# A change to a kernel

A Trainium2 kernel in Tile. Each change is traced through the code before it is run; then its result is given, and at the end why.

## The inputs

From the reference program:

~~~python
D_MODEL = 1024
BATCH = 1
SEQ = 1024
DEPTH = 2
GRID_W = 64
CTX_LEN = 256
N_HEADS = 8
N_KV_HEADS = 2
HEAD_DIM = D_MODEL // N_HEADS
Q_PER_KV = N_HEADS // N_KV_HEADS
ROPE_THETA = 10000.0
Q_BLOCK = 128
CONV_WIDTH = D_MODEL // 2
CONV_TAPS = 3
SGU_WIDTH = D_MODEL // 2
SGU_GROUPS = 8
SGU_GROUP_DIM = SGU_WIDTH // SGU_GROUPS
CHUNK = 128
MIX_IN = 3 * CONV_WIDTH + 2 * SGU_WIDTH
MIX_OUT = CONV_WIDTH + SGU_WIDTH
FFN_HIDDEN = -(-8 * D_MODEL // (3 * 256)) * 256
ALPHA = (2.0 * DEPTH) ** 0.25
BETA = (8.0 * DEPTH) ** -0.25
N_EVEN = (DEPTH + 1) // 2
N_ODD = DEPTH // 2
LN_EPS = 1e-5
RMS_EPS = 1e-6
kernel_name = "hybrid_conv_sgu_gqa_prefix_deepnorm"
_drawn_inputs = setup_inputs
def setup_inputs(seed: int = 0) -> dict:
    key = jax.random.key(seed)
    ks = jax.random.split(key, 21)
    f32 = jnp.float32
    nrm = lambda k, shape, s: jax.random.normal(k, shape, f32) * s
    D = D_MODEL
    return {
        "x": nrm(ks[0], (BATCH, SEQ, D), 1.0),
        "c": nrm(ks[1], (BATCH, D), 1.0),
        "ctx": nrm(ks[2], (BATCH, CTX_LEN, D), 1.0),
        "c_ctx": nrm(ks[3], (D,), 1.0),
        "ada_w": nrm(ks[4], (DEPTH, D, 6 * D), 0.5 * D ** -0.5),
        "ada_b": nrm(ks[5], (DEPTH, 6 * D), 0.01),
        "ln_g": 1.0 + nrm(ks[6], (DEPTH, 2, D), 0.05),
        "ln_b": nrm(ks[7], (DEPTH, 2, D), 0.01),
        "ffn_w_in": nrm(ks[8], (DEPTH, D, 2 * FFN_HIDDEN), D ** -0.5),
        "ffn_w_out": nrm(ks[9], (DEPTH, FFN_HIDDEN, D), BETA * FFN_HIDDEN ** -0.5),
        "mix_w_in": nrm(ks[10], (N_EVEN, D, MIX_IN), D ** -0.5),
        "conv_w": nrm(ks[11], (N_EVEN, CONV_TAPS, CONV_WIDTH), CONV_TAPS ** -0.5),
        "sgu_ln_g": 1.0 + nrm(ks[12], (N_EVEN, SGU_WIDTH), 0.05),
        "sgu_ln_b": nrm(ks[13], (N_EVEN, SGU_WIDTH), 0.01),
        "sgu_w": nrm(ks[14], (N_EVEN, SGU_GROUPS, CHUNK, CHUNK), CHUNK ** -0.5),
        "sgu_b": 1.0 + nrm(ks[15], (N_EVEN, SGU_GROUPS, CHUNK), 0.01),
        "mix_w_out": nrm(ks[16], (N_EVEN, MIX_OUT, D), BETA * MIX_OUT ** -0.5),
        "attn_w_qkv": nrm(ks[17], (N_ODD, D, (N_HEADS + 2 * N_KV_HEADS) * HEAD_DIM), D ** -0.5),
        "q_norm_g": 1.0 + nrm(ks[18], (N_ODD, HEAD_DIM), 0.05),
        "k_norm_g": 1.0 + nrm(ks[19], (N_ODD, HEAD_DIM), 0.05),
        "attn_w_out": nrm(ks[20], (N_ODD, N_HEADS * HEAD_DIM, D), BETA * (N_HEADS * HEAD_DIM) ** -0.5),
    }
def setup_inputs(seed=0):
    import zlib
    import numpy as np
    out = dict(_drawn_inputs(seed))
    spreads = {}
    factors = {'ctx': 8.0,
     'c_ctx': 8.0,
     'ada_b': 8.0,
     'ln_b': 2.796,
     'sgu_ln_g': 8.0,
     'sgu_ln_b': 8.0,
     'sgu_b': 8.0,
     'q_norm_g': 8.0,
     'k_norm_g': 8.0}
    for name, (base, spread) in spreads.items():
        noise = np.random.default_rng([zlib.crc32(name.encode()), seed]).standard_normal(out[name].shape)
        drawn = base * np.exp(spread * noise) if base else spread * noise
        out[name] = __import__('jax').numpy.asarray(drawn.astype(out[name].dtype))
    for name, factor in factors.items():
        out[name] = (out[name] * factor).astype(out[name].dtype)
    return out
~~~

## The kernel

This version passes the check below.

~~~python
from contextlib import ExitStack
import concourse.bass as bass
import concourse.tile as tile
from concourse import mybir
from concourse.masks import make_identity
from concourse._compat import with_exitstack
F32 = mybir.dt.float32
F32R = mybir.dt.float32r
AF = mybir.ActivationFunctionType
ALU = mybir.AluOpType
AX = mybir.AxisListType
P = 128
D = 1024
KD = 8
SEQ = 1024
CTX = 256
HID = 2816
NJ = 22
ALPHA = 4.0 ** 0.25
LN_EPS = 1e-5
RMS_EPS = 1e-6
SCALE = 128.0 ** -0.5
@with_exitstack
def hybrid_kernel(ctx: ExitStack, tc: tile.TileContext, A, out):
    nc = tc.nc
    PS = bass.MemoryType.PSUM
    NU = 61
    LASTK = 3
    CF = False
    ENG = [nc.gpsimd]
    const = ctx.enter_context(tc.tile_pool(name="const", bufs=1))
    small = ctx.enter_context(tc.tile_pool(name="small", bufs=2))
    tp = ctx.enter_context(tc.tile_pool(name="tp", bufs=3))
    up = ctx.enter_context(tc.tile_pool(name="up", bufs=NU))
    dp = ctx.enter_context(tc.tile_pool(name="dp", bufs=1, space=bass.MemoryType.DRAM))
    bpA = tc.tile_pool(name="bpA", bufs=3)
    bp = bpA.__enter__()
    wpA = tc.tile_pool(name="wpA", bufs=4)
    wp = wpA.__enter__()
    def U(shape, dt):
        return up.tile(shape, dt, tag="u", name="u")
    def T():
        return tp.tile([P, 512], F32, tag="tt", name="tt", bufs=3)
    def M2(shape):
        return tp.tile(shape, F32, tag="m2", name="m2", bufs=5)
    def after(inst, deps):
        for d in deps:
            tc.add_manual_dep(
                inst.ins, d.ins.name,
                mybir.DependencyInfo(mybir.DependencyClass.NoSync, mybir.DependencyReason.DATA),
                reason="phase order")
    ident = const.tile([P, P], F32, name="ident")
    make_identity(nc, ident)
    mhalf = const.tile([P, 4], F32, name="mhalf")
    nc.vector.memset(mhalf, -0.5)
    cc = const.tile([P, KD, 2], F32, name="cc")
    nc.sync.dma_start(out=cc, in_=A["cc"])
    sc = const.tile([P, KD, 2], F32, name="sc")
    nc.scalar.activation(sc, cc, AF.Silu)
    mrow = dp.tile([2, 2, 6, D], F32, name="mrow")
    def prep(src, gate=None, lo_eng=None):
        wf = wp.tile([P, 1024], F32, tag="wf", name="wf", bufs=4)
        nc.sync.dma_start(out=wf, in_=src)
        if gate is not None:
            nc.vector.tensor_tensor(out=wf, in0=wf, in1=gate, op=ALU.mult)
        hi = wp.tile([P, 1024], F32R, tag="hi", name="hi", bufs=4)
        nc.scalar.copy(hi, wf)
        lo = wp.tile([P, 1024], F32R, tag="lo", name="lo", bufs=4)
        (lo_eng or nc.vector).tensor_tensor(out=lo, in0=wf, in1=hi.bitcast(F32), op=ALU.subtract)
        return hi, lo
    def mm3(ps, s, m, first, last):
        nc.tensor.matmul(ps, s[0], m[0], start=first, stop=False)
        nc.tensor.matmul(ps, s[0], m[1], start=False, stop=False)
        return nc.tensor.matmul(ps, s[1], m[0], start=False, stop=last)
    def bg_ada():
        todo = [(0, 2, (0, 1)), (0, 3, (0, 1)), (0, 4, (0, 1)), (0, 5, (0, 1)),
                (1, 0, (0, 1)), (1, 1, (0, 1)), (1, 2, (0,)), (1, 3, (0,)), (1, 4, (0,)), (1, 5, (0,))]
        for l, ch, vecs in todo:
            for hf in range(2):
                c0 = ch * D + hf * 512
                ac = bp.tile([P, 2, 512], F32, tag="big", name="ac")
                i1 = nc.gpsimd.memset(ac, 0.0)
                if "start" in marks:
                    after(i1, [marks["start"]])
                for v in vecs:
                    nc.sync.dma_start(out=ac[0:1, v, :], in_=A["ada_b"][l:l + 1, c0:c0 + 512])
                for kp in range(4):
                    aw = bp.tile([P, 2, 512], F32, tag="big", name="aw")
                    i1 = nc.sync.dma_start(
                        out=aw, in_=A["ada_w"][l, kp * 256:(kp + 1) * 256, c0:c0 + 512].rearrange("(a p) n -> p a n", p=P))
                    if "start" in marks:
                        after(i1, [marks["start"]])
                    for a in range(2):
                        for v in vecs:
                            nc.vector.scalar_tensor_tensor(
                                out=ac[:, v, :], in0=aw[:, a, :], scalar=sc[:, kp * 2 + a, v:v + 1],
                                in1=ac[:, v, :], op0=ALU.mult, op1=ALU.add)
                    yield
                rd = bp.tile([P, 2, 512], F32, tag="big", name="rd")
                for v in vecs:
                    nc.gpsimd.partition_all_reduce(rd[:, v, :], ac[:, v, :], P, bass.bass_isa.ReduceOp.add)
                    nc.sync.dma_start(out=mrow[v:v + 1, l, ch, hf * 512:(hf + 1) * 512], in_=rd[0:1, v, :])
                yield
                marks.pop("start", None)
            done.add((l, ch))
        while True:
            yield
    marks = {}
    done = set()
    bg = bg_ada()
    def need(l, ch):
        while (l, ch) not in done:
            next(bg)
    def step(n=1):
        for _ in range(n):
            next(bg)
    def cols(v, l, ch):
        need(l, ch)
        t = const.tile([P, KD], F32, name=f"col{v}{l}{ch}")
        nc.sync.dma_start(out=t, in_=mrow[v, l, ch].rearrange("(k p) -> p k", p=P))
        return t
    def mod_cols(v, l, sub, ln):
        sh, s1 = cols(v, l, 3 * sub), cols(v, l, 3 * sub + 1)
        g, b = lnc[:, ln[0], ln[1], 0, :], lnc[:, ln[0], ln[1], 1, :]
        s = const.tile([P, KD], F32, name=f"ms{v}{l}{sub}")
        o = const.tile([P, KD], F32, name=f"mo{v}{l}{sub}")
        nc.vector.tensor_scalar(out=s1, in0=s1, scalar1=1.0, scalar2=None, op0=ALU.add)
        nc.vector.tensor_tensor(out=s, in0=s1, in1=g, op=ALU.mult)
        nc.vector.tensor_tensor(out=o, in0=s1, in1=b, op=ALU.mult)
        nc.vector.tensor_tensor(out=o, in0=o, in1=sh, op=ALU.add)
        return s, o
    def gate_bc(v, l, ch):
        need(l, ch)
        t = tp.tile([P, D], F32, tag="gate", name="gate", bufs=1)
        nc.sync.dma_start(out=t, in_=mrow[v:v + 1, l, ch, :].partition_broadcast(P))
        return t
    def split_mod(src, s, o, hi, lo, f_act=False):
        n = hi.shape[-1]
        nc.scalar.activation(hi, src, AF.Identity, bias=o, scale=s)
        f = T()
        if f_act:
            nc.scalar.activation(f[:, :n], src, AF.Identity, bias=o, scale=s)
        else:
            nc.vector.tensor_scalar(out=f[:, :n], in0=src, scalar1=s, scalar2=o, op0=ALU.mult, op1=ALU.add)
        return nc.vector.tensor_tensor(out=lo, in0=f[:, :n], in1=hi.bitcast(F32), op=ALU.subtract)
    def split(src, hi, lo):
        nc.scalar.copy(hi, src)
        return nc.vector.tensor_tensor(out=lo, in0=src, in1=hi.bitcast(F32), op=ALU.subtract)
    def ln_norm(a, act=False):
        st = small.tile([P, 2, 6], F32, tag="st", name="st")
        for h in range(2):
            nc.vector.bn_stats(out=st[:, h, :], in_=a[h])
        mv = small.tile([P, 2], F32, tag="mv", name="mv")
        nc.vector.bn_aggr(out=mv, in_=st)
        ve = small.tile([P, 1], F32, tag="ve", name="ve")
        nc.vector.tensor_scalar(out=ve, in0=mv[:, 1:2], scalar1=LN_EPS, scalar2=None, op0=ALU.add)
        rs = small.tile([P, 1], F32, tag="rs", name="rs")
        marks["pow"] = nc.gpsimd.tensor_tensor(out=rs, in0=ve, in1=mhalf[:, 0:1], op=ALU.pow)
        if act:
            nb = small.tile([P, 1], F32, tag="nb", name="nb")
            nc.vector.tensor_scalar(out=nb, in0=mv[:, 0:1], scalar1=rs[:, 0:1], scalar2=-1.0, op0=ALU.mult, op1=ALU.mult)
        for h in range(2):
            if act:
                nc.scalar.activation(a[h], a[h], AF.Identity, bias=nb, scale=rs[:, 0:1])
            else:
                nc.vector.tensor_scalar(out=a[h], in0=a[h], scalar1=mv[:, 0:1], scalar2=rs[:, 0:1],
                                        op0=ALU.subtract, op1=ALU.mult)
    def ln_row(nm, l, i, h, scale=True):
        t = M2([P, 512])
        nc.sync.dma_start(out=t, in_=A[nm][l, i:i + 1, h * 512:(h + 1) * 512].partition_broadcast(P))
        if scale:
            nc.gpsimd.tensor_scalar(out=t, in0=t, scalar1=ALPHA, scalar2=1.0, op0=ALU.mult, op1=ALU.mult)
        return t
    def resid(tiles, l, i, engs, then=None):
        for h in range(2):
            g, b = ln_row("ln_g", l, i, h), ln_row("ln_b", l, i, h)
            for t, a in enumerate(tiles):
                eng = engs[t % len(engs)]
                i1 = eng.tensor_tensor(out=a[h], in0=a[h], in1=g, op=ALU.mult)
                eng.tensor_tensor(out=a[h], in0=a[h], in1=b, op=ALU.add)
                if eng is nc.gpsimd:
                    after(i1, [marks["pow"]])
                if then is not None:
                    then(t, h)
    deferred = []
    def run_deferred():
        while deferred:
            deferred.pop(0)()
    def ln_mod(pp, acc, so):
        n = len(acc) * P
        res = []
        for k in range(KD):
            ps = pp.tile([P, 512], F32, tag="tr", name="tr", bufs=2)
            for i, a in enumerate(acc):
                nc.tensor.transpose(ps[:, i * P:(i + 1) * P], a[k // 4][:, (k % 4) * P:(k % 4 + 1) * P], ident)
            if n == 512:
                hi, lo = U([P, 512], F32R), U([P, 512], F32R)
            else:
                t = U([P, 2, n], F32R)
                hi, lo = t[:, 0, :], t[:, 1, :]
            split_mod(ps[:, :n], so[0][:, k:k + 1], so[1][:, k:k + 1], hi, lo, True)
            res.append((hi, lo))
        return res
    def out_block(pp, acts, ws, acc, groups, xres=None, xscale=1.0):
        K = len(ws)
        for g in groups:
            nt = acts[g][0][0].shape[-1] // P
            for i in range(nt):
                t = g * 4 + i
                if xres is not None:
                    acc[t] = [U([P, 512], F32), U([P, 512], F32)]
                for h in range(2):
                    ps = pp.tile([P, 512], F32, tag="mm", name="mm", bufs=6)
                    for k in range(K):
                        a = acts[g][k]
                        mm3(ps, (a[0][:, i * P:(i + 1) * P], a[1][:, i * P:(i + 1) * P]),
                            (ws[k][0][:, h * 512:(h + 1) * 512], ws[k][1][:, h * 512:(h + 1) * 512]),
                            k == 0, k == K - 1)
                    if xres is not None:
                        xr = M2([P, 512])
                        nc.sync.dma_start(out=xr, in_=xres[t * P:(t + 1) * P, h * 512:(h + 1) * 512])
                        nc.vector.scalar_tensor_tensor(out=acc[t][h], in0=xr, scalar=xscale, in1=ps,
                                                       op0=ALU.mult, op1=ALU.add)
                    else:
                        nc.vector.tensor_tensor(out=acc[t][h], in0=acc[t][h], in1=ps, op=ALU.add)
    def in_tile(pp, w, hT, g):
        ps = pp.tile([P, 512], F32, tag="mm", name="mm", bufs=6)
        n = hT[g][0][0].shape[-1]
        for k in range(KD):
            sl = slice(k * P, (k + 1) * P)
            mm3(ps[:, :n], (w[0][:, sl], w[1][:, sl]), hT[g][k], k == 0, k == KD - 1)
        return ps[:, :n]
    def act_pair(n):
        if n == 512:
            return U([P, 512], F32R), U([P, 512], F32R)
        t = U([P, 2, n], F32R)
        return t[:, 0, :], t[:, 1, :]
    def mixer(pp, hT, v, xsrc, acc, wv=None, hook=None):
        groups = list(range(len(hT)))
        n = hT[0][0][0].shape[-1]
        T_ = n * len(groups)
        nt = T_ // P
        wv = wv or [prep(A["w_v"][i]) for i in range(4)]
        vn = []
        pvs = {}
        if v == 0:
            pvs = {t: pp.tile([P, 512], F32, tag="mm", name="mm", bufs=6) for t in range(4)}
            for k in range(KD):
                ks = slice((k % 2) * 512, (k % 2) * 512 + 512)
                hk, w = hT[0][k], wv[k // 2]
                for t in range(4):
                    mm3(pvs[t], (hk[0][:, t * P:t * P + P], hk[1][:, t * P:t * P + P]), (w[0][:, ks], w[1][:, ks]),
                        k == 0, k == KD - 1)
        for t in range(nt):
            ps = pvs.get(t)
            if ps is None:
                ps = pp.tile([P, 512], F32, tag="mm", name="mm", bufs=6)
                g, c = divmod(t * P, n)
                for k in range(KD):
                    a, w = hT[g][k], wv[k // 2]
                    ks = slice((k % 2) * 512, (k % 2) * 512 + 512)
                    mm3(ps, (a[0][:, c:c + P], a[1][:, c:c + P]), (w[0][:, ks], w[1][:, ks]), k == 0, k == KD - 1)
            y = U([P, 512], F32)
            nc.scalar.activation(y, ps, AF.Gelu)
            st = small.tile([P, 6], F32, tag="st1", name="st1")
            nc.vector.bn_stats(out=st, in_=y)
            mv = small.tile([P, 2], F32, tag="mv", name="mv")
            nc.vector.bn_aggr(out=mv, in_=st)
            ve = small.tile([P, 1], F32, tag="ve", name="ve")
            nc.vector.tensor_scalar(out=ve, in0=mv[:, 1:2], scalar1=LN_EPS, scalar2=None, op0=ALU.add)
            rs = small.tile([P, 1], F32, tag="rs", name="rs")
            marks["pow"] = nc.gpsimd.tensor_tensor(out=rs, in0=ve, in1=mhalf[:, 0:1], op=ALU.pow)
            nc.vector.tensor_scalar(out=y, in0=y, scalar1=mv[:, 0:1], scalar2=rs[:, 0:1], op0=ALU.subtract, op1=ALU.mult)
            vn.append(y)
            step(3 if v == 0 and t >= 4 else 0)
        run_deferred()
        last = None
        npg = n // P
        acts = {g: [] for g in groups}
        def sgu(m):
            w = prep(A["w_m"][12 + m])
            wb = M2([P, 3, P])
            nc.sync.dma_start(out=wb[:, 0:2, :], in_=A["sgu_wT"][:, 2 * m:2 * m + 2, :])
            for q in range(2):
                nc.sync.dma_start(out=wb[q * 64:(q + 1) * 64, 2, :],
                                  in_=A["sgu_bias"][2 * m + q:2 * m + q + 1, :].partition_broadcast(64))
            pr = pp.tile([P, 512], F32, tag="tr", name="tr", bufs=2)
            for q in range(2):
                nc.tensor.matmul(pr[q * 64:(q + 1) * 64, 0:P], ones, wb[:, q, :], start=True, stop=True)
            nc.vector.scalar_tensor_tensor(out=wb[:, 2, :], in0=pr[:, 0:P], scalar=sgb[:, 4 + m:5 + m], in1=wb[:, 2, :],
                                           op0=ALU.mult, op1=ALU.add)
            for g in groups:
                ps = in_tile(pp, w, hT, g)
                gu = T()
                nc.scalar.activation(gu[:, :n], ps, AF.Gelu)
                pg = pp.tile([P, 512], F32, tag="tr", name="tr", bufs=2)
                for c in range(npg):
                    for q in range(2):
                        nc.tensor.matmul(pg[q * 64:(q + 1) * 64, c * P:(c + 1) * P],
                                         vn[g * npg + c][:, (2 * m + q) * 64:(2 * m + q + 1) * 64],
                                         wb[:, q, :], start=True, stop=True)
                y = T()
                nc.vector.scalar_tensor_tensor(out=y[:, :n].rearrange("p (c x) -> p c x", x=P),
                                               in0=pg[:, :n].rearrange("p (c x) -> p c x", x=P),
                                               scalar=sgb[:, m:m + 1],
                                               in1=wb[:, 2:3, :].to_broadcast([P, npg, P]),
                                               op0=ALU.mult, op1=ALU.add)
                nc.vector.tensor_tensor(out=y[:, :n], in0=y[:, :n], in1=gu[:, :n], op=ALU.mult)
                hi, lo = act_pair(n)
                split(y[:, :n], hi, lo)
                acts[g].append((hi, lo))
        def conv(m):
            wc = prep(A["w_m"][4 + m])
            wh = prep(A["w_m"][8 + m])
            wb = prep(A["w_m"][m])
            z = bp.tile([P, SEQ + 2], F32, tag="big", name="z")
            nc.vector.memset(z[:, 0:1], 0.0)
            nc.vector.memset(z[:, T_ + 1:T_ + 2], 0.0)
            for g in groups:
                pc = in_tile(pp, wc, hT, g)
                gc = T()
                nc.scalar.copy(gc[:, :n], pc)
                ph = in_tile(pp, wh, hT, g)
                nc.vector.tensor_tensor(out=z[:, 1 + g * n:1 + g * n + n], in0=ph, in1=gc[:, :n], op=ALU.mult)
            for g in groups:
                pb = in_tile(pp, wb, hT, g)
                t = T()
                tn = t[:, :n]
                nc.vector.tensor_scalar(out=tn, in0=z[:, 1 + g * n:1 + g * n + n], scalar1=cw[:, m, 1:2],
                                        scalar2=None, op0=ALU.mult)
                nc.vector.scalar_tensor_tensor(out=tn, in0=z[:, g * n:g * n + n], scalar=cw[:, m, 0:1], in1=tn,
                                               op0=ALU.mult, op1=ALU.add)
                nc.vector.scalar_tensor_tensor(out=tn, in0=z[:, 2 + g * n:2 + g * n + n], scalar=cw[:, m, 2:3], in1=tn,
                                               op0=ALU.mult, op1=ALU.add)
                nc.vector.tensor_tensor(out=tn, in0=pb, in1=tn, op=ALU.mult)
                hi, lo = act_pair(n)
                ins = split(tn, hi, lo)
                acts[g].append((hi, lo))
            return ins
        gate = [None]
        def flush(ks, first):
            nonlocal acts
            if gate[0] is None:
                gate[0] = gate_bc(v, 0, 2)
            ws = [prep(A["w_mo"][k], gate[0]) for k in ks]
            out_block(pp, acts, ws, acc, groups, xsrc if first else None, ALPHA)
            acts = {g: [] for g in groups}
        n_st = 2 if v == 0 else 0
        order = [(sgu, m, 4 + m) for m in range(4)] + [(conv, m, m) for m in range(4)]
        if v == 1 and CF:
            order = order[4:] + order[:4]
        cuts = [4, 5, 8] if LASTK < 4 else [4, 8]
        ks, first = [], True
        for i, (f, m, k) in enumerate(order):
            last = f(m)
            step(n_st)
            ks.append(k)
            if i == 7 and hook is not None:
                hook(last)
            if i + 1 in cuts:
                flush(ks, first)
                ks, first = [], False
        return last
    def ffn(pp, l, hT, v, acc, nb=2, steps=0, hook=None):
        groups = list(range(len(hT)))
        n = hT[0][0][0].shape[-1]
        gate = gate_bc(v, l, 5)
        def block_in(b):
            acts = {g: [] for g in groups}
            wg = [(prep(A["ffn_in"][l, j]), prep(A["ffn_in"][l, NJ + j])) for j in range(b * nb, b * nb + nb)]
            for g in groups:
                for w in wg:
                    pg = in_tile(pp, w[0], hT, g)
                    sg = T()
                    nc.scalar.activation(sg[:, :n], pg, AF.Silu)
                    pu = in_tile(pp, w[1], hT, g)
                    nc.vector.tensor_tensor(out=sg[:, :n], in0=pu, in1=sg[:, :n], op=ALU.mult)
                    hi, lo = act_pair(n)
                    marks["in"] = split(sg[:, :n], hi, lo)
                    acts[g].append((hi, lo))
            return acts
        pend = {g: [] for g in groups}
        j0 = 0
        def out(n):
            nonlocal pend, j0
            ws = [prep(A["ffn_out"][l, j0 + q], gate) for q in range(n)]
            out_block(pp, {g: pend[g][:n] for g in groups}, ws, acc, groups)
            pend = {g: pend[g][n:] for g in groups}
            j0 += n
        nblk = NJ // nb
        for b in range(nblk):
            cur = block_in(b)
            run_deferred()
            if b == nblk - 1:
                out(2 * nb - LASTK)
            elif b > 0:
                out(nb)
            pend = {g: pend[g] + cur[g] for g in groups}
            step(steps)
        if hook is not None:
            hook()
        out(LASTK)
    ppA = tc.tile_pool(name="ppA", bufs=1, space=PS)
    pp = ppA.__enter__()
    lnc = const.tile([P, 2, 2, 2, KD], F32, name="lnc")
    cw = const.tile([P, 4, 3], F32, name="cw")
    sgb = const.tile([P, 8], F32, name="sgb")
    ones = const.tile([P, 64], F32, name="ones")
    nc.vector.memset(ones, 1.0)
    bcol = const.tile([P, 2, KD], F32, name="bcol")
    wv = []
    m0s = const.tile([P, 2, KD, 2], F32, name="m0s")
    hT = [[], []]
    xf = {}
    for k in range(KD):
        prow = pp.tile([P, 512], F32, tag="mm", name="mm", bufs=6)
        pcol = pp.tile([P, 512], F32, tag="tr", name="tr", bufs=2)
        for ch in range(2):
            aw = wp.tile([P, KD, P], F32, tag="wf", name="wf", bufs=4)
            nc.sync.dma_start(out=aw, in_=A["ada_w"][0, :, ch * D + k * P:ch * D + (k + 1) * P].rearrange(
                "(a p) n -> p a n", p=P))
            for a in range(KD):
                nc.tensor.matmul(prow[0:2, ch * P:(ch + 1) * P], sc[:, a, :], aw[:, a, :], start=a == 0, stop=a == KD - 1)
        if k == 0:
            nc.sync.dma_start(out=bcol, in_=A["ada_b0"])
        xf[k] = U([P, 512], F32)
        nc.sync.dma_start(out=xf[k], in_=A["xT"][k, :, 0:512])
        rw = M2([P, 2 * P])
        nc.vector.tensor_copy(out=rw[0:2, :], in_=prow[0:2, 0:2 * P])
        for ch in range(2):
            nc.tensor.transpose(pcol[:, ch * 2:ch * 2 + 2], rw[0:2, ch * P:(ch + 1) * P], ident[0:2, 0:2])
            nc.vector.tensor_scalar(out=m0s[:, ch, k, :], in0=pcol[:, ch * 2:ch * 2 + 2], scalar1=bcol[:, ch, k:k + 1],
                                    scalar2=float(ch), op0=ALU.add, op1=ALU.add)
        hi, lo = U([P, 512], F32R), U([P, 512], F32R)
        split_mod(xf[k], m0s[:, 1, k, 0:1], m0s[:, 0, k, 0:1], hi, lo)
        hT[0].append((hi, lo))
        if k % 2 == 0:
            wv.append(prep(A["w_v"][k // 2]))
        if k == 1:
            nc.sync.dma_start(out=lnc, in_=A["lnc"])
            nc.sync.dma_start(out=cw, in_=A["convw"])
            nc.sync.dma_start(out=sgb, in_=A["sgu_gb"])
    for k in range(KD):
        xf = U([P, 512], F32)
        nc.sync.dma_start(out=xf, in_=A["xT"][k, :, 512:1024])
        hi, lo = U([P, 512], F32R), U([P, 512], F32R)
        marks["start"] = split_mod(xf, m0s[:, 1, k, 0:1], m0s[:, 0, k, 0:1], hi, lo)
        hT[1].append((hi, lo))
    hc = [[]]
    def ctx_start(last):
        for q in range(2):
            xf = wp.tile([P, 1024], F32, tag="wf", name="wf", bufs=4)
            nc.sync.dma_start(out=xf.rearrange("p (k n) -> p k n", n=CTX),
                              in_=A["cxT"][q * 4:(q + 1) * 4].rearrange("k p n -> p k n"))
            for kk in range(4):
                k = q * 4 + kk
                hi, lo = act_pair(CTX)
                src = xf[:, kk * CTX:(kk + 1) * CTX]
                i1 = nc.scalar.activation(hi, src, AF.Identity, bias=m0s[:, 0, k, 1:2], scale=m0s[:, 1, k, 1:2])
                f = T()
                i2 = nc.vector.tensor_scalar(out=f[:, :CTX], in0=src, scalar1=m0s[:, 1, k, 1:2], scalar2=m0s[:, 0, k, 1:2],
                                             op0=ALU.mult, op1=ALU.add)
                nc.vector.tensor_tensor(out=lo, in0=f[:, :CTX], in1=hi.bitcast(F32), op=ALU.subtract)
                after(i1, [last])
                after(i2, [last])
                hc[0].append((hi, lo))
    acc = {}
    last = mixer(pp, hT, 0, A["x"], acc, wv, ctx_start)
    so = mod_cols(0, 0, 1, (0, 0))
    hT = []
    for g in range(2):
        for t in range(4 * g, 4 * g + 4):
            ln_norm(acc[t])
        hT.append(ln_mod(pp, [acc[t] for t in range(4 * g, 4 * g + 4)], so))
    accl = [acc[t] for t in range(8)]
    deferred.append(lambda: resid(accl, 0, 0, ENG))
    accc = {}
    mixer(pp, hc, 1, A["cx"], accc)
    xn_d = dp.tile([CTX, D], F32, name="xn_d")
    for t in range(2):
        ln_norm(accc[t])
        for h in range(2):
            nc.sync.dma_start(out=xn_d[t * P:(t + 1) * P, h * 512:(h + 1) * 512], in_=accc[t][h])
    hcf = []
    def ctx_ffn_start():
        so = mod_cols(1, 0, 1, (0, 0))
        accc.clear()
        for t in range(2):
            accc[t] = [U([P, 512], F32), U([P, 512], F32)]
            for h in range(2):
                i1 = nc.sync.dma_start(out=accc[t][h], in_=xn_d[t * P:(t + 1) * P, h * 512:(h + 1) * 512])
                after(i1, [marks["in"]])
        hcf.append(ln_mod(pp, [accc[0], accc[1]], so))
        resid([accc[0], accc[1]], 0, 0, [nc.vector])
    ffn(pp, 0, hT, 0, acc, steps=7, hook=ctx_ffn_start)
    so = mod_cols(0, 1, 0, (0, 1))
    xr_d = dp.tile([SEQ, D], F32, name="xr_d")
    hT = []
    for g in range(2):
        for t in range(4 * g, 4 * g + 4):
            ln_norm(acc[t])
        hT.append(ln_mod(pp, [acc[t] for t in range(4 * g, 4 * g + 4)], so))
    accl2 = [acc[t] for t in range(8)]
    deferred.append(lambda: resid(accl2, 0, 1, ENG, lambda t, h: nc.sync.dma_start(
        out=xr_d[t * P:(t + 1) * P, h * 512:(h + 1) * 512], in_=accl2[t][h])))
    hc = hcf
    ffn(pp, 0, hc, 1, accc)
    so = mod_cols(1, 1, 0, (0, 1))
    for t in range(2):
        ln_norm(accc[t])
    hc = [ln_mod(pp, [accc[0], accc[1]], so)]
    gqk = M2([P, 4, P])
    nc.sync.dma_start(out=gqk.rearrange("p a b -> p (a b)"), in_=A["gqk"].partition_broadcast(P))
    def tables(w, g):
        C, S = U([P, 4, P], F32), U([P, 4, P], F32)
        nc.sync.dma_start(out=C, in_=A["cosT"][:, 4 * g:4 * g + 4, :])
        nc.sync.dma_start(out=S, in_=A["sinT"][:, 4 * g:4 * g + 4, :])
        nc.gpsimd.tensor_tensor(out=C, in0=C, in1=gqk[:, 2 * w:2 * w + 1, :].to_broadcast([P, 4, P]), op=ALU.mult)
        nc.gpsimd.tensor_tensor(out=S, in0=S, in1=gqk[:, 2 * w + 1:2 * w + 2, :].to_broadcast([P, 4, P]), op=ALU.mult)
        return C, S
    def rms_rope(ps, nh, tab, i, g_only=None):
        n = nh * P
        sq = T()
        nc.scalar.activation(sq[:, :n], ps, AF.Square)
        ms = small.tile([P, 4], F32, tag="ms", name="ms")
        nc.vector.tensor_reduce(out=ms[:, :nh], in_=sq[:, :n].rearrange("p (h d) -> p h d", d=P), axis=AX.X, op=ALU.add)
        nc.vector.tensor_scalar(out=ms[:, :nh], in0=ms[:, :nh], scalar1=1.0 / P, scalar2=RMS_EPS, op0=ALU.mult, op1=ALU.add)
        rs = small.tile([P, 4], F32, tag="rs4", name="rs4")
        nc.gpsimd.tensor_tensor(out=rs[:, :nh], in0=ms[:, :nh], in1=mhalf[:, :nh], op=ALU.pow)
        o = T()
        ov = o[:, :n].rearrange("p (h d) -> p h d", d=P)
        pv = ps.rearrange("p (h d) -> p h d", d=P)
        if g_only is None:
            C, S = tab
            nc.vector.tensor_tensor(out=ov, in0=pv, in1=C[:, i:i + 1, :].to_broadcast([P, nh, P]), op=ALU.mult)
            s2 = sq[:, :n].rearrange("p (h a b c) -> p h a b c", a=2, b=2, c=32)
            p2 = ps.rearrange("p (h a b c) -> p h a b c", a=2, b=2, c=32)
            S2 = S[:, i, :].rearrange("p (a b c) -> p a b c", a=2, b=2, c=32)
            for b in range(2):
                for a in range(2):
                    nc.vector.tensor_tensor(out=s2[:, :, a, b, :], in0=p2[:, :, a, 1 - b, :],
                                            in1=S2[:, a:a + 1, b, :].to_broadcast([P, nh, 32]), op=ALU.mult)
            nc.gpsimd.tensor_tensor(out=ov, in0=ov, in1=sq[:, :n].rearrange("p (h d) -> p h d", d=P), op=ALU.add)
        else:
            nc.vector.tensor_tensor(out=ov, in0=pv, in1=g_only.to_broadcast([P, nh, P]), op=ALU.mult)
        nc.vector.tensor_tensor(out=ov, in0=ov, in1=rs[:, :nh].unsqueeze(2).to_broadcast([P, nh, P]), op=ALU.mult)
        return o
    def tok_mm(hTg, c, w):
        ps = pp.tile([P, 512], F32, tag="mm", name="mm", bufs=6)
        for k in range(KD):
            a, ww = hTg[k], w[k // 2]
            ks = slice((k % 2) * 512, (k % 2) * 512 + 512)
            mm3(ps, (a[0][:, c:c + P], a[1][:, c:c + P]), (ww[0][:, ks], ww[1][:, ks]), k == 0, k == KD - 1)
        return ps
    q_d = dp.tile([8, 2, 2, P, 512], F32, name="q_d")
    qT = {}
    qtab = [tables(0, 0), tables(0, 1)]
    for half in range(2):
        wq = [prep(A["wq"][half, i]) for i in range(4)]
        for t in range(8):
            g, i = divmod(t, 4)
            ps = tok_mm(hT[g], i * P, wq)
            q = rms_rope(ps, 4, qtab[g], i)
            tr = pp.tile([P, 512], F32, tag="tr", name="tr", bufs=2)
            for h in range(4):
                nc.tensor.transpose(tr[:, h * P:(h + 1) * P], q[:, h * P:(h + 1) * P], ident)
            hi, lo = U([P, 512], F32R), U([P, 512], F32R)
            split(tr, hi, lo)
            if g == 0:
                qT[t, half] = (hi, lo)
            else:
                nc.sync.dma_start(out=q_d[t, half, 0], in_=hi.bitcast(F32))
                nc.sync.dma_start(out=q_d[t, half, 1], in_=lo.bitcast(F32))
    wkv = [prep(A["wkv"][i]) for i in range(4)]
    kT, V = {}, []
    def kv_tile(hTg, c, tab, i):
        ps = tok_mm(hTg, c, wkv)
        k = rms_rope(ps[:, 0:256], 2, tab, i, None if tab is not None else gqk[:, 2:3, :])
        v = U([P, 2, 256], F32R)
        split(ps[:, 256:512], v[:, 0, :], v[:, 1, :])
        return k, v
    Vc = []
    ktr = [pp.tile([P, 512], F32, tag="tr", name="tr", bufs=2) for _ in range(2)]
    for t in range(2):
        k, v = kv_tile(hc[0], t * P, None, 0)
        Vc.append(v)
        for kv in range(2):
            nc.tensor.transpose(ktr[kv][:, t * P:(t + 1) * P], k[:, kv * P:(kv + 1) * P], ident)
    for kv in range(2):
        c = U([P, 2, 256], F32R)
        split(ktr[kv][:, 0:256], c[:, 0, :], c[:, 1, :])
        kT[kv, 2] = (c[:, 0, :], c[:, 1, :])
    for g in range(2):
        ktab = tables(1, g)
        ktr = [pp.tile([P, 512], F32, tag="tr", name="tr", bufs=2) for _ in range(2)]
        for i in range(4):
            k, v = kv_tile(hT[g], i * P, ktab, i)
            V.append(v)
            for kv in range(2):
                nc.tensor.transpose(ktr[kv][:, i * P:(i + 1) * P], k[:, kv * P:(kv + 1) * P], ident)
        for kv in range(2):
            hi, lo = U([P, 512], F32R), U([P, 512], F32R)
            split(ktr[kv], hi, lo)
            kT[kv, g] = (hi, lo)
    V += Vc
    ppA.__exit__(None, None, None)
    wpA.__exit__(None, None, None)
    bpA.__exit__(None, None, None)
    NK = 10
    ppB = tc.tile_pool(name="ppB", bufs=1, space=PS, reuse_waits="tile")
    pa = ppB.__enter__()
    apB = tc.tile_pool(name="apB", bufs=8, reuse_waits="tile")
    ap = apB.__enter__()
    oT = {}
    units = [(t, kv, p) for t in range(8) for kv in range(2) for p in range(2)]
    NB = NK // 2
    st = {}
    norm = []
    def load_q(n):
        t, kv, p = units[n]
        if t >= 4 and p == 0:
            qT[t, kv] = (U([P, 512], F32R), U([P, 512], F32R))
            for x in range(2):
                i1 = nc.sync.dma_start(out=qT[t, kv][x].bitcast(F32), in_=q_d[t, kv, x])
                after(i1, [norm[2 * (n - 6)]])
    def score_a(n, h):
        t, kv, p = units[n]
        q = [x[:, (2 * p + h) * P:(2 * p + h + 1) * P] for x in qT[t, kv]]
        pt = ap.tile([P, 1280], F32, tag="pt", name="pt")
        sa = pa.tile([P, 1024], F32, tag="sa", name="sa", bufs=2)
        sb = pa.tile([P, 512], F32, tag="tr", name="tr", bufs=4)
        mm3(sb[:, 0:256], q, kT[kv, 2], True, True)
        nc.scalar.copy(pt[:, 1024:1280], sb[:, 0:256])
        mm3(sa[:, 0:512], q, kT[kv, 0], True, True)
        st[n, h] = (pt, sa, q)
    def score_b(n, h):
        t, kv, p = units[n]
        pt, sa, q = st[n, h]
        mm3(sa[:, 512:1024], q, kT[kv, 1], True, True)
        mx = small.tile([P, 2], F32, tag="mx", name="mx", bufs=4)
        nc.vector.tensor_reduce(out=mx[:, 1:2], in_=pt[:, 1024:1280], axis=AX.X, op=ALU.max)
        nc.vector.tensor_reduce(out=mx[:, 0:1], in_=sa, axis=AX.X, op=ALU.max)
        nm = small.tile([P, 1], F32, tag="nm", name="nm", bufs=4)
        nc.vector.tensor_scalar(out=nm, in0=mx[:, 0:1], scalar1=mx[:, 1:2], scalar2=-SCALE, op0=ALU.max, op1=ALU.mult)
        ss = small.tile([P, 2], F32, tag="ss", name="ss", bufs=4)
        nc.scalar.activation(pt[:, 0:1024], sa, AF.Exp, bias=nm, scale=SCALE, accum_out=ss[:, 0:1])
        nc.scalar.activation(pt[:, 1024:1280], pt[:, 1024:1280], AF.Exp, bias=nm, scale=SCALE, accum_out=ss[:, 1:2])
        st[n, h] = (pt, ss)
    def score_c(n, h):
        pt, ss = st[n, h]
        rc = small.tile([P, 1], F32, tag="rc", name="rc", bufs=4)
        nc.vector.tensor_tensor(out=rc, in0=ss[:, 0:1], in1=ss[:, 1:2], op=ALU.add)
        nc.vector.reciprocal(out=rc, in_=rc)
        norm.append(nc.gpsimd.tensor_scalar(out=pt, in0=pt, scalar1=rc, scalar2=1.0, op0=ALU.mult, op1=ALU.mult))
    def trans(n, k2):
        tr = pa.tile([P, 512], F32, tag="tr", name="tr", bufs=4)
        for kk in range(2):
            for h in range(2):
                nc.tensor.transpose(tr[:, kk * 256 + h * P:kk * 256 + (h + 1) * P],
                                    st[n, h][0][:, (k2 * 2 + kk) * P:(k2 * 2 + kk + 1) * P], ident)
        ph, pl = ap.tile([P, 512], F32R, tag="ph", name="ph", bufs=NPH), U([P, 512], F32R)
        split(tr, ph, pl)
        st[n, "p", k2] = (ph, pl)
    def pv(n, k2):
        t, kv, p = units[n]
        if k2 == 0:
            st[n, "o"] = pa.tile([P, 512], F32, tag="tr", name="tr", bufs=4)
        po = st[n, "o"]
        ph, pl = st.pop((n, "p", k2))
        for kk in range(2):
            kt = k2 * 2 + kk
            v = V[kt]
            cs = slice(kv * P, (kv + 1) * P)
            ms = slice(kk * 256, (kk + 1) * 256)
            mm3(po[:, 0:256], (v[:, 0, cs], v[:, 1, cs]), (ph[:, ms], pl[:, ms]), kt == 0, kt == NK - 1)
        if k2 == NB - 1:
            if p == 0:
                oT[t, kv] = (U([P, 512], F32R), U([P, 512], F32R))
            hi, lo = (x[:, p * 256:(p + 1) * 256] for x in oT[t, kv])
            split(po[:, 0:256], hi, lo)
    LOOK, LAG = 2, 1
    NPH = 8
    N = len(units)
    def score_piece(n, i):
        if not 0 <= n < N:
            return
        if i == 0:
            load_q(n)
            score_a(n, 0)
        elif i == 1:
            score_b(n, 0)
        elif i == 2:
            score_a(n, 1)
        elif i == 3:
            score_b(n, 1)
            score_c(n, 0)
        elif i == 4:
            score_c(n, 1)
    for n in range(LOOK):
        for i in range(5):
            score_piece(n, i)
    for b in range(N * NB + LAG):
        n, k2 = divmod(b, NB)
        if n < N:
            trans(n, k2)
        score_piece(n + LOOK, k2)
        if b >= LAG:
            pv(*divmod(b - LAG, NB))
    ppB.__exit__(None, None, None)
    apB.__exit__(None, None, None)
    ppC = tc.tile_pool(name="ppC", bufs=1, space=PS, reuse_waits="tile")
    pp = ppC.__enter__()
    wpC = tc.tile_pool(name="wpC", bufs=4, reuse_waits="tile")
    wp = wpC.__enter__()
    gate = gate_bc(0, 1, 2)
    acc = {}
    for kv in range(2):
        ws = [prep(A["wo"][kv * 4 + h], gate) for h in range(4)]
        for t in range(8):
            a = [[x[:, h * P:(h + 1) * P] for x in oT[t, kv]] for h in range(4)]
            if kv == 0:
                acc[t] = [U([P, 512], F32), U([P, 512], F32)]
            for h in range(2):
                ps = pp.tile([P, 512], F32, tag="mm", name="mm", bufs=6)
                for k in range(4):
                    mm3(ps, a[k], (ws[k][0][:, h * 512:(h + 1) * 512], ws[k][1][:, h * 512:(h + 1) * 512]), k == 0, k == 3)
                if kv == 0:
                    xr = M2([P, 512])
                    nc.sync.dma_start(out=xr, in_=xr_d[t * P:(t + 1) * P, h * 512:(h + 1) * 512])
                    nc.vector.tensor_tensor(out=acc[t][h], in0=xr, in1=ps, op=ALU.add)
                else:
                    nc.vector.tensor_tensor(out=acc[t][h], in0=acc[t][h], in1=ps, op=ALU.add)
    so = mod_cols(0, 1, 1, (1, 0))
    hT = []
    for g in range(2):
        for t in range(4 * g, 4 * g + 4):
            ln_norm(acc[t])
        hT.append(ln_mod(pp, [acc[t] for t in range(4 * g, 4 * g + 4)], so))
    accl3 = [acc[t] for t in range(8)]
    deferred.append(lambda: resid(accl3, 1, 0, ENG))
    ffn(pp, 1, hT, 0, acc)
    rows = [ln_row(nm, 1, 1, h, scale=False) for nm in ("ln_g", "ln_b") for h in range(2)]
    for t in range(8):
        ln_norm(acc[t], act=True)
        for h in range(2):
            nc.vector.tensor_tensor(out=acc[t][h], in0=acc[t][h], in1=rows[h], op=ALU.mult)
            eng = nc.vector if t == 7 and h == 1 else nc.gpsimd
            eng.tensor_tensor(out=acc[t][h], in0=acc[t][h], in1=rows[2 + h], op=ALU.add)
            nc.sync.dma_start(out=out[t * P:(t + 1) * P, h * 512:(h + 1) * 512], in_=acc[t][h])
    ppC.__exit__(None, None, None)
    wpC.__exit__(None, None, None)
def _layouts(i):
    import numpy as np
    f = lambda a: np.ascontiguousarray(a)
    a = {k: np.asarray(v) for k, v in i.items()}
    x, cx = a["x"][0], a["ctx"][0]
    r = {}
    r["x"], r["cx"] = f(x), f(cx)
    r["xT"] = f(x.T).reshape(KD, P, SEQ)
    r["cxT"] = f(cx.T).reshape(KD, P, CTX)
    r["cc"] = f(np.stack([a["c"][0].reshape(KD, P).T, a["c_ctx"].reshape(KD, P).T], axis=-1))
    r["ada_w"], r["ada_b"] = f(a["ada_w"]), f(a["ada_b"])
    r["ada_b0"] = f(a["ada_b"][0, :2 * D].reshape(2, KD, P).transpose(2, 0, 1))
    r["ln_g"], r["ln_b"] = f(a["ln_g"]), f(a["ln_b"])
    cl = lambda z: z.reshape(2, 2, KD, P).transpose(3, 0, 1, 2)
    r["lnc"] = f(np.stack([cl(a["ln_g"]), cl(a["ln_b"])], axis=3))
    mt = lambda w: f(w.reshape(KD, P, -1, P).transpose(2, 1, 0, 3)).reshape(-1, P, KD * P)
    pairs = lambda w: f(w.reshape(4, 2, P, 512).transpose(0, 2, 1, 3)).reshape(4, P, 1024)
    w = a["mix_w_in"][0]
    r["w_m"] = mt(w[:, :2048])
    r["w_v"] = pairs(w[:, 2048:])
    r["convw"] = f(a["conv_w"][0].reshape(3, 4, P).transpose(2, 1, 0))
    r["sgu_gb"] = f(np.concatenate([a["sgu_ln_g"][0].reshape(4, P).T, a["sgu_ln_b"][0].reshape(4, P).T], axis=1))
    r["sgu_wT"] = f(a["sgu_w"][0].transpose(2, 0, 1))
    r["sgu_bias"] = f(a["sgu_b"][0])
    r["w_mo"] = f(a["mix_w_out"][0]).reshape(KD, P, D)
    r["ffn_in"] = f(np.stack([mt(a["ffn_w_in"][l]) for l in range(2)]))
    r["ffn_out"] = f(a["ffn_w_out"]).reshape(2, NJ, P, D)
    qkv = a["attn_w_qkv"][0]
    r["wq"] = f(np.stack([pairs(qkv[:, h * 512:(h + 1) * 512]) for h in range(2)]))
    r["wkv"] = pairs(qkv[:, 1024:])
    r["wo"] = f(a["attn_w_out"][0]).reshape(KD, P, D)
    sw = lambda g: g.reshape(2, 2, 32)[:, ::-1, :].reshape(P)
    qg, kg = a["q_norm_g"][0], a["k_norm_g"][0]
    r["gqk"] = f(np.concatenate([qg, sw(qg), kg, sw(kg)])).reshape(1, 4 * P)
    n = np.arange(SEQ)
    inv = 10000.0 ** (-np.arange(32, dtype=np.float64) / 32)
    inv = inv.astype(np.float32)
    ar = ((n // 64).astype(np.float32)[:, None] * inv).astype(np.float64)
    ac = ((n % 64).astype(np.float32)[:, None] * inv).astype(np.float64)
    cos = np.concatenate([np.cos(ar), np.cos(ar), np.cos(ac), np.cos(ac)], axis=1).astype(np.float32)
    sin = np.concatenate([-np.sin(ar), np.sin(ar), -np.sin(ac), np.sin(ac)], axis=1).astype(np.float32)
    tk = lambda z: f(z.reshape(8, P, P).transpose(1, 0, 2))
    r["cosT"], r["sinT"] = tk(cos), tk(sin)
    return r
def kernel(**inputs):
    import concourse.bacc as _bacc
    from concourse.bass_utils import run_bass_kernel_spmd as _run
    arrays = _layouts(inputs)
    nc = _bacc.Bacc("TRN2", target_bir_lowering=False, num_devices=1)
    aps = {n: nc.dram_tensor(f"in_{n}", v.shape, mybir.dt.from_np(v.dtype), kind="ExternalInput").ap()
           for n, v in arrays.items()}
    out = nc.dram_tensor("out_0", (SEQ, D), F32, kind="ExternalOutput").ap()
    with tile.TileContext(nc, schedule_with_timeline_sim=True) as tc:
        hybrid_kernel(tc, aps, out)
    r = _run(nc, [{f"in_{n}": v for n, v in arrays.items()}], core_ids=[0])
    return r.results[0]["out_0"].reshape(1, SEQ, D)
~~~

## The check

Each version is built for the chip and then run in the instruction-level simulator with its race detector on. The run must end, and the outputs must be finite and agree with the reference within bounds. A version can fail by a data race, a semaphore race, a deadlock, NaN or inf, wrong values, a read of memory that it has not written, or a refusal by the build. The simulator fills memory that was never written with NaN and refuses most reads of bytes that still belong to an earlier tile. Tile gives a tile its slot at its first write; tiles of one tag take their slots in the order in which the code first writes them, while other ready work may be reordered; a deadlock over slots is found when the kernel is built.

## Change 1, to the kernel above

~~~diff
--- before.py
+++ after.py
@@ -24,7 +24,7 @@
 def hybrid_kernel(ctx: ExitStack, tc: tile.TileContext, A, out):
     nc = tc.nc
     PS = bass.MemoryType.PSUM
-    NU = 61
+    NU = 60
     LASTK = 3
     CF = False
     ENG = [nc.gpsimd]
@@ -40,7 +40,7 @@
     def U(shape, dt):
         return up.tile(shape, dt, tag="u", name="u")
     def T():
-        return tp.tile([P, 512], F32, tag="tt", name="tt", bufs=3)
+        return tp.tile([P, 512], F32, tag="tt", name="tt", bufs=4)
     def M2(shape):
         return tp.tile(shape, F32, tag="m2", name="m2", bufs=5)
     def after(inst, deps):
~~~

### Trace

1. Hunk 1: `NU = 61` becomes `NU = 60`, so pool `up`, tag `u`, loses one slot. Hunk 2: `T()` goes from `bufs=3` to `bufs=4`, so tag `tt` in pool `tp` gains one slot. No shape, index, PSUM tag or explicit semaphore changes.

2. Space. A `u` tile is at most 512 fp32 per partition, 2048 B; `[P, 2, 256]` is also 2048 B. A `tt` tile is 2048 B. Before: 61 × 2048 + 3 × 2048 = 131072 B. After: 60 × 2048 + 4 × 2048 = 131072 B. Growth is zero, so placement is not at risk.

3. Does the extra `tt` slot change any value? Every `T()` tile is written over `[:, :n]` before it is read over the same `[:, :n]`, for example `f[:, :n]` in `split_mod` and `gc[:, :n]` in `conv`. More rotation alters timing only.

4. The `u` count, first mixer. `hT` holds 2 groups × 8 × 2 = 32, `vn` 8, sgu `acts` 4 × 2 × 2 = 16: 56. At the first flush `vn` is dead; 32 + 16 plus `acc` for t = 0..3 (8) is 56. Group 0's acts then die and t = 4..7 take 8 more: 56 again. Afterwards 32 + 16 = 48. The last three convs add at most 12, which is 60 even if no `hT` tile is freed. This closes at 60.

5. Second mixer, `mixer(pp, hc, 1, A["cx"], accc)`. Live on entry: `hc` is 8 tiles (`act_pair(CTX)` gives one `[P, 2, 256]` tile per k); `acc` is 8 × 2 = 16, still needed by `ffn(pp, 0, hT, 0, acc, ...)`; the new `hT` from `ln_mod` is 32, also read by that ffn. Total 56. The deferred `resid` works in place and frees nothing.

6. `vn` adds 2: 58. sgu m = 0, 1 add 1 each: 60. The act of m = 2 would be the 61st. Is that already fatal? The matmuls of m = 3 into `pg` read `vn` and need no `u` slot: m = 2's `y` waits in one `tt` slot, m = 3 needs `gu` and its `pg`, and `tr` (2 bufs) turns over once m = 2's `y` is computed. These may run ahead and free both `vn` tiles. Then m = 2 and m = 3 fit: 56 + 4 = 60. This place survives by reordering.

7. Flush at cut 4. `acc[t] = [U(...), U(...)]` for t = 0, 1 wants 4 slots while 60 are held. The four `ps` tiles fit in `mm` (6 bufs) and the four `xr` in `m2` (5 bufs), so all matmuls can finish before any add is placed; the 4 acts then die. `accc` takes their slots: 8 + 16 + 32 + 4 = 60. Full, yet still moving.

8. Next is conv m = 0, with `hi, lo = act_pair(n)`: the 61st tile. Which of the 60 can be released first?
   - `acc` and `hT` (48) wait for the x ffn, whose own `act_pair` tiles come later in tag `u`.
   - `accc` (4) is updated by the later flushes.
   - `hc` (8) is read by `in_tile(pp, wb, hT, g)` up to conv m = 3.

9. Can conv m = 1..3 run ahead, as in step 6? `cuts = [4, 5, 8]` because `LASTK` is 3, so a flush follows conv 0 at once. Its four `ps` tiles carry tag `mm` and must first be written before conv 1's `pc`, which has the same tag. The first of those matmuls reads `acts[0]` from conv 0, namely the tile with no slot. So conv 1 cannot start, `hc` is never released, and the cycle is closed: conv 0's act → `hc` release → conv 3 → flush `ps` → conv 0's act.

10. Does the fourth `tt` slot open it? No: the block lies in `u` and in the order of `mm`. With 61 slots conv 0's act takes the last one, the flush frees it, conv 1 takes it, and conv 2 waits in `tt` while conv 3 reads `hc` and frees 8. The count therefore agrees with the old constant.

11. Later phases need no count, since building reaches this cycle first. No new unordered access appears. The forecast is a deadlock over slots of tag `u`, found at build on any schedule that keeps the first-write order.

Verdict before the run: it deadlocks (chance of passing: 4 in 100).

### Result

The version deadlocked.

~~~text
DeadlockException: Deadlock detected!
Tile hi_3746 (needed by I-3747, InstTensorCopy from kernel.py::67) is waiting for a slot of tag 'hi' (without tag= or offset=, a tile's tag is its name) of pool 'wpA' (bufs=4); all of that tag's slots are held by hi_3613, hi_3639, hi_3645, hi_3651.
Tile z_3869 (needed by I-3870, InstMemset from kernel.py::317) is waiting for a slot of tag 'big' of pool 'bpA' (bufs=3); all of that tag's slots are held by ac_2775, z_3655, z_3762.
Tile u_3607 (needed by I-3608, InstTensorCopy from kernel.py::147) is waiting for a slot of tag 'u' (without tag= or offset=, a tile's tag is its name) of pool 'up' (bufs=60); all of that tag's slots are held by u_1327, u_1328, u_1361, u_1362, u_1395, u_1396, u_1429, u_1430, u_1463, u_1464, u_1497, u_1498, u_1531, u_1532, u_1565, u_1566, u_2523, u_2528, u_2533, u_2538, u_2545, u_2550, u_2555, u_2560, u_2842, u_2843, u_2853, u_2854, u_2864, u_2865, u_2875, u_2876, u_2886, u_2887, u_2897, u_2898, u_2908, u_2909, u_2919, u_2920, u_2974, u_2975, u_2985, u_2986, u_2996, u_2997, u_3007, u_3008, u_30 [cut]
Tile wf_3857 (needed by I-3858, InstDMACopy from kernel.py::63) is waiting for a slot of tag 'wf' (without tag= or offset=, a tile's tag is its name) of pool 'wpA' (bufs=4); all of that tag's slots are held by wf_3744, wf_3750, wf_3756, wf_3851.
Tile m2_9268 (needed by I-9269, InstDMACopy from kernel.py::170) is waiting for a slot of tag 'm2' (without tag= or offset=, a tile's tag is its name) of pool 'tp' (bufs=5); all of that tag's slots are held by m2_8635, m2_8638, m2_8645, m2_8648, m2_9265.
If the tiles on a line above must be live at the same time, raise bufs= for their tag or give some of them another tag.
  line 804, in kernel: with tile.TileContext(nc, schedule_with_timeline_sim=True) as tc:
~~~

## Trying a fix

Steps 8 and 9 found this: `u_3607`, waiting at `bufs=60`, fits conv 0's act in `mixer(pp, hc, 1, A["cx"], accc)`, and the waiting `z_3869` agrees. `NU = 60` set it off. The context call must read `hc` through conv 3 before another flush claims `mm`.

~~~diff
--- before.py
+++ after.py
@@ -350,5 +350,5 @@
         if v == 1 and CF:
             order = order[4:] + order[:4]
-        cuts = [4, 5, 8] if LASTK < 4 else [4, 8]
+        cuts = [4, 5, 8] if LASTK < 4 and v == 0 else [4, 8]
         ks, first = [], True
         for i, (f, m, k) in enumerate(order):
~~~

With no flush after conv 0, its result waits in `tt` beside those of convs 1 and 2; conv 3's `gc` and then its result use the fourth slot. All `hc` reads end and free 8 `u` tiles for 4 acts. The last flush holds 4 weight pairs, which fit. The `v == 0` call stays unchanged, and space does not grow. The risk is a later phase that stands at exactly 60, such as the context ffn, where two acts must wait in `tt`. Chance of passing: 86 in 100.

The patched version passed the check.

The run confirms that the merged flush breaks the cycle and that no later phase deadlocks at `bufs=60`; the patched version was not run on a chip. The patch cures the fault and keeps both hunks; the context call now flushes conv 0's result together with those of convs 1 to 3. "The context call must read `hc`" is too strong: by step 10's count, a 61st `u` slot also lets the call finish.

## Why change 1 failed

The rule that decides the case is stated with the check: tiles of one tag are first written in code order. A result that finds no slot can wait in `tt` only while the later reads that free older tiles do not stand, in tag `mm`, behind a matmul that consumes that result.

Before the change `NU = 61` protected these lines: conv 0's act had the last slot, and the flush at cut 5 gave it back.

On a chip. The build stops while the instructions are being ordered, so no program exists and nothing reaches a chip.

The trace in hindsight. Steps 8 and 9 decided it.

Step 9's "So conv 1 cannot start" is false. `z_3655` and `hi_3639`, `hi_3645`, `hi_3651` show its preps and `z` placed, and `z_3762` shows conv 2's `z` placed as well. What could not start was conv 1's `pc` matmul.

The other counts hold: 131072 B before and after in step 2, 56 in step 5, 60 in steps 4, 6 and 7. Step 10 is right that the fourth `tt` slot alone does not open the cycle. In the patched version that slot has a use: by the code's count, three conv results wait while conv 3 still needs a `tt` tile.

The first result settles that steps 6 and 7 were passable by reordering, since the block lies after them. The four `accc` tiles are counted from the code, not read in the message.

To carry over. When a shared tag loses a slot, count its live tiles at each short-lived write, and check whether a consumer of that single tile stands, by the first-write order of another tag, ahead of the reads that would free older tiles.
